# A change to a kernel

A Trainium2 kernel in raw Bass. Each change is traced through the code before it is run; then its result is given, and at the end why.

## The inputs

From the reference program:

~~~python
D_MODEL = 2048
BATCH = 1
SEQ = 256
DEPTH = 1
GLA_HEADS = 4
GLA_DK = 128
GLA_DV = 256
GLA_RANK = 16
GLA_GATE_TEMP = 16.0
GLA_CHUNK = 64
GLA_K = GLA_HEADS * GLA_DK
GLA_V = GLA_HEADS * GLA_DV
MOBA_HEADS = 8
MOBA_HD = 128
MOBA_W = MOBA_HEADS * MOBA_HD
MOBA_BLOCK = 256
MOBA_TOPK = 3
MOBA_QCHUNK = 32
IN_SIZES = (GLA_K, GLA_K, GLA_V, GLA_V, GLA_RANK, MOBA_W, MOBA_W, MOBA_W, D_MODEL, D_MODEL)
IN_WIDTH = sum(IN_SIZES)
FFN_DIM = 5632
CONV_WIDTH = 3
N_MOD = 6
EPS = 1e-6
kernel_name = "hybrid_gla_moba_convffn_block"
_drawn_inputs = setup_inputs
def setup_inputs(seed: int = 0) -> dict:
    key = jax.random.key(seed)
    ks = jax.random.split(key, 20)
    D, L = D_MODEL, DEPTH
    def w(k, shape, fan_in, s=1.0):
        return jax.random.normal(k, shape, jnp.float32) * (s * fan_in ** -0.5)
    def gain(k, shape):
        return 1.0 + 0.05 * jax.random.normal(k, shape, jnp.float32)
    return {
        "x": jax.random.normal(ks[0], (BATCH, SEQ, D), jnp.float32),
        "c": jax.random.normal(ks[1], (BATCH, D), jnp.float32),
        "w_ada": w(ks[2], (L, D, N_MOD * D), D, 0.5),
        "b_ada": 0.02 * jax.random.normal(ks[3], (L, N_MOD * D), jnp.float32),
        "g_pre_mix": gain(ks[4], (L, D)),
        "w_in": w(ks[5], (L, D, IN_WIDTH), D),
        "w_alpha_up": w(ks[6], (L, GLA_RANK, GLA_K), GLA_RANK),
        "b_alpha": 0.1 * jax.random.normal(ks[7], (L, GLA_K), jnp.float32),
        "g_gla_head": gain(ks[8], (L, GLA_DV)),
        "w_gla_out": w(ks[9], (L, GLA_V, D), GLA_V),
        "w_moba_out": w(ks[10], (L, MOBA_W, D), MOBA_W),
        "w_o": w(ks[11], (L, D, D), D),
        "g_post_mix": gain(ks[12], (L, D)),
        "g_pre_ffn": gain(ks[13], (L, D)),
        "w_up": w(ks[14], (L, D, 2 * FFN_DIM), D),
        "w_conv": w(ks[15], (L, CONV_WIDTH, 2 * FFN_DIM), CONV_WIDTH),
        "b_conv": 0.02 * jax.random.normal(ks[16], (L, 2 * FFN_DIM), jnp.float32),
        "w_down": w(ks[17], (L, FFN_DIM, D), FFN_DIM),
        "g_post_ffn": gain(ks[18], (L, D)),
    }
def setup_inputs(seed=0):
    import zlib
    import numpy as np
    out = dict(_drawn_inputs(seed))
    spreads = {}
    factors = {'b_alpha': 4.361,
     'g_gla_head': 4.412,
     'g_post_mix': 3.842,
     'g_pre_ffn': 2.85,
     'b_conv': 7.648,
     'g_post_ffn': 4.078}
    for name, (base, spread) in spreads.items():
        noise = np.random.default_rng([zlib.crc32(name.encode()), seed]).standard_normal(out[name].shape)
        drawn = base * np.exp(spread * noise) if base else spread * noise
        out[name] = __import__('jax').numpy.asarray(drawn.astype(out[name].dtype))
    for name, factor in factors.items():
        out[name] = (out[name] * factor).astype(out[name].dtype)
    return out
~~~

## The kernel

This version passes the check below. Parts that the changes do not touch are left out, as marked.

~~~python
import concourse.bass as bass
from concourse import mybir
from contextlib import ExitStack
F32 = mybir.dt.float32
F32R = mybir.dt.float32r
U8 = mybir.dt.uint8
ALU = mybir.AluOpType
ACT = mybir.ActivationFunctionType
AX = mybir.AxisListType
ds = bass.ds
P = 128
KB = 1024
def layer_kernel(nc, x, c, w_ada, b_ada, g_pre_mix, w_in, w_alpha_up, b_alpha, g_gla_head, w_gla_out,
                 w_moba_out, w_o, g_post_mix, g_pre_ffn, w_up, w_conv, b_conv, w_down, g_post_ffn, out):
    TOK, D = x.shape[1], x.shape[2]
    TT = TOK // P
    KT = D // P
    FFN = w_down.shape[1]
    FT = FFN // P
    RANK, GLA_K = w_alpha_up.shape[1], w_alpha_up.shape[2]
    DV = g_gla_head.shape[1]
    HEADS = GLA_K // P
    GLA_V = HEADS * DV
    MOBA_W = w_moba_out.shape[1]
    EPS = 1e-6
    SCALE = float(P) ** -0.5
    GATE_TEMP = 16.0
    CW = 2048
    C_GQ, C_GK, C_GV = 0, GLA_K, 2 * GLA_K
    C_GR = C_GV + GLA_V
    C_LOW = C_GR + GLA_V
    C_MQ = C_LOW + RANK
    C_MK, C_MV = C_MQ + MOBA_W, C_MQ + 2 * MOBA_W
    C_GA = C_MQ + 3 * MOBA_W
# ... lines 35 to 41 stand in the diff
    W_UP = W_WO + KT
    W_DOWN = W_UP + 4 * UP_ITERS
    GATE_CB = [list(range(8)), list(range(7, -1, -1))] * 2
    GATE_PAIR = [[0, 1, 2, 0, 1, 2, 0, 1], [1, 0, 2, 1, 0, 2, 1, 0]] * 2
    def gate_at(w):
        q, s = divmod(w if w < W_LOW else w - 1, 8)
        return q, s
    def gate_copied(q, s):
        return (q == 0 and s < 5) or (q == 1 and s < 3)
    def gate_stays(q, s):
        return q < 3 and s > 4
    def copies_through(q, s):
        return sum(gate_copied(a, b) for a in range(4) for b in range(8) if (a, b) <= (q, s))
    def adds_through(q, s):
        return sum(not gate_copied(a, b) and not gate_stays(a, b) for a in range(4) for b in range(8) if (a, b) <= (q, s))
    WIDE_FROM, WIDE_TO = 8, 68
    def unit_slot(u):
        return (2, 3, 0, 1)[u % 4] if WIDE_FROM <= u < WIDE_TO else u % 2
    def unit_fills(u):
        return sum(unit_slot(v) == unit_slot(u) for v in range(u + 1))
    def last_in_slot(u):
        return max((v for v in range(u) if unit_slot(v) == unit_slot(u)), default=-1)
    UNITS_3 = {25: 1, 26: 1, 27: 1, 28: 2, 29: 2, 30: 2, 31: 2, 32: 1}
    UNITS_H = [2, 1, 1, 1, 1, 1, 1, 2, 2, 2, 2, 2]
    UNITS_L = [2, 1, 1, 1, 1, 1, 1, 2, 2, 1, 0, 0]
    UNITS_M = [1] * 13 + [2] + [1] * 2
    assert sum(UNITS_3.values()) + (HEADS - 1) * sum(UNITS_H) + sum(UNITS_L) + sum(UNITS_M) == 6 * KT
    M_SH1, M_SC1, M_GT1, M_SH2, M_SC2, M_GT2 = range(6)
    PART_COL = [M_SH2 * D, M_SH2 * D + 1024, M_SC2 * D, M_SC2 * D + 1024, M_GT1 * D, M_GT1 * D + 1024, M_GT2 * D, M_GT2 * D + 1024]
    MERGE = [(0, 0, 0), (0, 1, 0), (1, 0, 0), (0, 0, 1), (1, 1, 0), (0, 1, 1), (1, 0, 1), (1, 1, 1),
# ... lines 72 to 83 left out
    with ctx:
        base = -(-nc.sbuf_base // 64) * 64
        def at(name, kb, shape, dt=F32):
            return nc.alloc_sbuf_tensor_at(name, [P] + shape, dt, offset=base + int(kb * KB))
        def sem(name):
            return ctx.enter_context(nc.semaphore(name))
        raw = at("raw", 0, [4, CW])
        lo = at("lo", 0, [4, CW], F32R)
        hi = at("hi", 32, [4, CW], F32R)
        hT = at("hT", 64, [KT, 2 * TOK], F32R)
        xT = at("xT", 64, [KT, 2 * TOK])
        og_om = at("og_om", 64, [16, 2 * TOK], F32R)
        yo = at("yo", 64, [TT, D])
        junk3 = at("junk3", 80, [4, 512])
        NCOL = 96 + 66 + 352
        cols = at("cols", 96, [NCOL])
        ident = at("ident", 98.25, [P])
        ones = at("ones", 98.75, [P])
        mods = at("mods", 99.25, [6, KT])
        ccol = at("ccol", 99.625, [KT])
        scol = at("scol", 99.6875, [KT])
        stat = at("stat", 99.75, [48])
        eps = at("eps", 99.9375, [1])
        modsf = mods[:, :, :].rearrange("p m k -> p (m k)")
        GA = at("GA", 100, [2, TT, D])
        junk = at("junk", 100, [D])
        yt = at("yt", 100, [TT, D])
        h32b = at("h32b", 116, [4, 4, P])
        junk2 = at("junk2", 124, [4, 512])
        diag = at("diag", 204.5, [TT, P])
        G2 = at("G2", 100, [D])
        cv = at("cv", 108, [2, TOK])
        ub = at("ub", 110, [2, TOK])
        up = at("up", 112, [2, TOK + 2])
        asp = at("asp", 116, [4, 2 * TOK], F32R)
        xn = at("xn", 132, [TT, D])
        zabs = at("zabs", 132, [TT, GLA_K])
        zmin = at("zmin", 136, [TT, GLA_K])
# ... lines 122 to 127 stand in the diff
        ada2 = at("ada2", 140, [2, 1024])
        ada = at("ada", 148, [2, 1024])
        maskf = at("maskf", 156, [8, P])
        acc_a = at("acc_a", 156, [1024])
        adar = at("adar", 160, [8, 1024])
        h32 = at("h32", 192, [4, TOK])
        rows = at("rows", 196, [6, P])
# ... lines 135 to 141 stand in the diff
        ot = at("ot", 171.5, [2, TOK])
        C = at("C", 173.5, [P])
        ssb = at("ssb", 175.5, [2, 2 * TOK])
        pT = at("pT", 179.5, [2, 3 * P])
        qk = at("qk", 182.5, [2, TOK])
        grt = at("grt", 184.5, [2, TOK])
        tg = at("tg", 186.5, [2, TOK])
        mqk = at("mqk", 188.5, [2, 2, TOK])
        vmv = at("vmv", 192.5, [TT, 512])
        tmp = at("tmp", 196.5, [2, 2, TOK])
        acc_b = at("acc_b", 200.5, [1024])
        causal = at("causal", 204.5, [2 * TOK])
        mask8 = at("mask8", 206.5, [8, P], U8)
        side8 = at("side8", 207.5, [2, P], U8)
        mT = at("mT", 160, [KT, 2 * TOK], F32R)
        G1 = at("G1", 192, [D])
        aT = at("aT", 160, [FT, TOK])
        ps = ctx.enter_context(nc.psum_tensor("ps", [P, 8, 512], F32))
        COL_PRE1, COL_PRE2, COL_GH, COL_CONV = 96, 128, 160, 162
        COL_CB = COL_CONV + 3 * 2 * FT
        def sems(names):
            return [sem(n) for n in names.split()]
        c_in, x_in, rows_in, gate_in, xr_in, bias_in, g1_in, g2_in = sems("c_in x_in rows_in gate_in xr_in bias_in g1_in g2_in")
        arr = sems("arr0 arr1 arr2 arr3")
        unit_in = sems("unit_in0 unit_in1 unit_in2 unit_in3 unit_in4 unit_in5 unit_in6 unit_in7")
        ada_in = sems("ada_in0 ada_in1 ada_in2 ada_in3")
        hi_done, lo_done, used = sems("hi_done lo_done used")
        pool_step, dve_step, act_step, conv_step = sems("pool_step dve_step act_step conv_step")
        unit_done, ada_used, acc_zero, mod_done, mods_ready, part_read = sems(
            "unit_done ada_used acc_zero mod_done mods_ready part_read")
# ... lines 172 to 176 left out
        low_x, low_ready, z_done, z_abs, z_ln, la_ready, tri_done, bT_ready = sems(
            "low_x low_ready z_done z_abs z_ln la_ready tri_done bT_ready")
# ... lines 179 to 225 left out
        def _(sp):
            def fill(w, dst, src):
                sp.dma_start(dst, src).then_inc(arr[w % 4], 16)
            def grid(w, n):
                return raw[:, w % 4, :].rearrange("p (k n) -> p k n", n=n)
# ... lines 231 to 234 left out
            def load_head(I, n):
                w = W_HEAD + HEAD_N * I + n
                if n < 2:
                    dst = raw[:, w % 4, :].rearrange("p (k two n) -> p k two n", two=2, n=P)
# ... lines 239 to 245 left out
            def load_row(w, src, kt):
                for j in range(2):
                    fill(w, raw[:, w % 4, 1024 * j:1024 * (j + 1)], src[:, kt, 1024 * j:1024 * (j + 1)])
# ... lines 249 to 257 left out
            for w in range(W_HEAD):
                if w >= 4:
                    sp.wait_ge(used, w - 3)
                if w == W_LOW:
# ... lines 262 to 293 left out
            with sp.Fori(0, FT // 4) as i:
                for n in range(4):
                    w = W_DOWN + n
                    sp.wait_ge(used, 4 * i + w - 3)
                    for j in range(2):
                        fill(w, raw[:, w % 4, 1024 * j:1024 * (j + 1)], wdn[:, ds(4 * i + n, 1), 1024 * j:1024 * (j + 1)])
# ... lines 300 to 307 left out
        def _(pool):
# ... lines 309 to 341 left out
            made(pool.memset(tri_back[:, :], 1.0 / GATE_TEMP))
            made(pool.affine_select(out=tri_back[:, :], in_=tri_back[:, :], compare_op=ALU.is_ge, fill=0.0, base=0,
                                    pattern=[[-1, P]], channel_multiplier=1))
            for u in range(8 * KT):
# ... lines 346 to 354 left out
                if u == 6 * KT + 2:
# ... lines 356 to 358 left out
                    pool.tensor_copy(hi[:, W_UP % 4, :], raw[:, W_UP % 4, :]).then_inc(hi_done, 1)
# ... lines 360 to 369 left out
        def _(act):
            steps = [0]
            def link(ins):
                steps[0] += 1
                ins.then_inc(act_step, 1)
                act.wait_ge(act_step, steps[0])
            def split_hi(w):
                act.wait_ge(arr[w % 4], fills(w))
                act.activation(hi[:, w % 4, :], raw[:, w % 4, :], ACT.Copy).then_inc(hi_done, 1)
# ... lines 379 to 389 left out
            act.dma_start(walpha[0:RANK, :], w_alpha_up[0]).then_inc(gate_in, 16)
            act.dma_start(walpha[RANK:RANK + 1, :], b_alpha).then_inc(gate_in, 16)
# ... lines 392 to 398 left out
            act.activation(cols[:, 0:426], ps[:, 0, 0:426], ACT.Copy).then_inc(cols_read, 1)
            act.activation(cols[:, 426:NCOL], ps[:, 1, 0:NCOL - 426], ACT.Copy).then_inc(cols_read, 1)
            act.wait_ge(cols_read, 1)
            act.activation(cols[:, COL_GH:COL_GH + 2], cols[:, COL_GH:COL_GH + 2], ACT.Copy, scale=0.5).then_inc(cols_read, 1)
            act.wait_ge(dve_step, 1)
            for tt in range(TT):
                act.activation(xn[:, tt, :], xn[:, tt, :], ACT.Copy, scale=stat[:, 2 + tt:3 + tt]).then_inc(xn_ready, 1)
            for b in range(8):
                act.wait_ge(xt_done, b + 1)
                two = ps[:, (b + 2) % 8, :].rearrange("p (k t) -> p k t", k=2)
                act.activation(xT[:, 2 * b:2 * b + 2, TOK:TOK + P], two[:, :, 0:P], ACT.Copy)
                act.activation(xT[:, 2 * b:2 * b + 2, TOK + P:], two[:, :, P:2 * P][:, :, ::-1], ACT.Copy).then_inc(xt_read, 1)
            def h_part(q):
                act.wait_ge(mods_ready, q + 1)
                act.wait_ge(h_ready, 2 * q)
                for j in range(2):
                    k = 4 * q + j
                    ins = act.activation(h32[:, j, :], xT[:, k, TOK:], ACT.Identity,
                                         bias=mods[:, M_SH1, k:k + 1], scale=mods[:, M_SC1, k:k + 1])
                ins.then_inc(h_act, 1)
                act.wait_ge(h_act, q)
                act.activation(hT[:, 4 * q:4 * q + 2, 0:TOK], h32[:, 0:2, :], ACT.Copy).then_inc(h_hi, 1)
                act.wait_ge(h_dve, q)
                act.activation(hT[:, 4 * q + 2:4 * q + 4, 0:TOK], h32[:, 2:4, :], ACT.Copy).then_inc(h_hi, 1)
            for w in range(3):
                split_hi(w)
            def gate_out(w):
                q, s = gate_at(w)
                if w != W_LOW and gate_copied(q, s):
                    cb, pair = GATE_CB[q][s], GATE_PAIR[q][s]
                    act.wait_ge(used, w + 1)
                    act.activation(GA[:, cb // 4, :, 512 * (cb % 4):512 * (cb % 4 + 1)], ps[:, 2 * pair:2 * pair + 2, :],
                                   ACT.Copy).then_inc(gate_copy, 1)
            for w in range(W_HEAD):
                if 0 < w < W_LOW:
                    gate_out(w - 1)
                if w < W_LOW and w % 8 == 6:
                    h_part(w // 8 + 1)
                split_hi(w + 3)
# ... lines 438 to 443 stand in the diff
                    act.wait_ge(z_abs, 1)
                    link(act.activation(zabs[:, :, :], zabs[:, :, :], ACT.Exp, scale=-1.0))
                    act.activation(zabs[:, :, :], zabs[:, :, :], ACT.Ln, bias=1.0).then_inc(z_ln, 1)
            def tail(prev, n):
                if n == 0:
                    for hd in range(2):
                        act.wait_ge(pt_done, 2 * prev + hd + 1)
                        act.activation(pT[:, hd, :], ps[:, 6 + hd, 0:3 * P], ACT.Copy).then_inc(ptc_done, 1)
                    act.wait_ge(evac, 5 * prev + 5)
                    act.activation(tg[:, :, :], grt[:, :, :], ACT.Tanh, scale=0.5).then_inc(tanh_done, 1)
                if n == 2:
                    t = om_tile(2 * prev)
                    act.wait_ge(pv_done, prev + 1)
                    if om_tile(2 * prev) >= 8:
                        act.wait_ge(ada_used, WIDE_TO)
                    act.activation(oo[:, t:t + 2, :], ps[:, 6:8, 0:TOK], ACT.Copy).then_inc(om_f, 1)
            def token_major(prev):
                act.wait_ge(rr_ready, prev + 1)
                for t in range(TT):
                    act.activation(ot[:, t, :], ps[:, 4, DV * t:DV * (t + 1)], ACT.Copy, scale=stat[:, 14 + t:15 + t]).then_inc(ot_done, 1)
            def branch_hi(chunk):
                cs = slice(4 * chunk, 4 * chunk + 4)
                act.activation(og_om[:, cs, 0:TOK], oo[:, cs, :], ACT.Copy).then_inc(oo_hi, 1)
            for I in range(HEADS):
                for n in range(HEAD_N):
                    w = W_HEAD + HEAD_N * I + n
                    if I and n == 0:
                        token_major(I - 1)
                    if I == HEADS - 1 and n == HEAD_N - 1:
# ... lines 473 to 477 left out
                    if n in (1, 3, 5, 9, 11):
# ... lines 479 to 481 left out
                        if g == 0:
                            if I:
                                act.wait_ge(evac, 5 * I - 1)
                            act.activation(tmp[:, 0, 0, :], ps[:, b, TOK:], ACT.Copy, scale=SCALE).then_inc(cross, 1)
                            act.activation(tmp[:, 0, 1, :], ps[:, b + 1, TOK:], ACT.Copy).then_inc(cross, 1)
                        elif g == 3:
                            act.activation(vmv[:, :, :], ps[:, b:b + 2, :], ACT.Copy).then_inc(vm_evac, 1)
                        else:
# ... lines 490 to 492 left out
                            act.activation(tmp[:, slot, :, :], ps[:, b:b + 2, TOK:], ACT.Copy).then_inc(cross, 1)
# ... lines 494 to 496 left out
                    if n == 3:
                        act.wait_ge(gram_done, 9 * I + 2)
                        act.activation(A[:, 1, :], ps[:, 5, 0:P], ACT.Copy).then_inc(a01_done, 1)
# ... lines 500 to 522 left out
            def merged_hi(cb):
# ... lines 524 to 526 left out
                act.activation(mT[:, 4 * cb:4 * cb + 4, 0:P], four[:, :, 0:P], ACT.Copy)
                act.activation(mT[:, 4 * cb:4 * cb + 4, P:TOK], four[:, :, P:TOK][:, :, ::-1], ACT.Copy).then_inc(mt_hi, 1)
# ... lines 529 to 566 left out
            def h2_round(b):
# ... lines 568 to 572 left out
                act.activation(hT[:, k0:k0 + 4, P * tt:P * (tt + 1)], h32b[:, slot, :, :], ACT.Copy).then_inc(h2_hi, 1)
# ... lines 574 to 609 left out
            def up_tasks(i, g, slots):
# ... lines 611 to 613 left out
                act.activation(cv[:, :, :], ps[:, 2 * g:2 * g + 2, TOK:], ACT.Copy).then_inc(cross5, 1)
# ... lines 615 to 622 left out
            def act_hi(kt, k):
                act.activation(asp[:, k, 0:TOK], aT[:, ds(kt, 1), :], ACT.Copy).then_inc(a_hi, 1)
            def up_pass(i, last=False, tasks=(1, 3)):
                for n in range(4):
# ... lines 627 to 633 left out
                    act.activation(hi[:, w % 4, :], raw[:, w % 4, :], ACT.Copy).then_inc(hi_done, 1)
            up_pass(0, tasks=(2, 3))
            with act.Fori(1, UP_ITERS - 1) as i:
                up_pass(i)
            up_pass(UP_ITERS - 1, True)
            def down_step(i, n, split):
                w = W_DOWN + n
                act.wait_ge(used, 4 * i + w + 1)
                act_hi(4 * i + n + 4, n)
                if split:
                    act.wait_ge(arr[(w + 3) % 4], 32 * i + fills(w + 3))
                    act.activation(hi[:, (w + 3) % 4, :], raw[:, (w + 3) % 4, :], ACT.Copy).then_inc(hi_done, 1)
            with act.Fori(0, FT // 4 - 1) as i:
                for n in range(4):
                    down_step(i, n, True)
            split_hi(W_DOWN + FT - 1)
            for tt in range(TT):
                for b in range(4):
                    y_square(1, tt, b)
                y_root(1, tt)
        @block.vector
        def _(dve):
            steps = [0]
            def link(ins, wait=True):
                ins.then_inc(dve_step, 1)
                steps[0] += 1
                if wait:
                    linked()
                return steps[0]
            def linked(k=None):
# ... lines 664 to 669 stand in the diff
                dve.wait_ge(unit_in[u % 8], 16 * (u // 8) + 16)
                a = acc0[:, q % 2, :, :].rearrange("p m n -> p (m n)")
                if t == 0:
                    ins = dve.tensor_scalar(a, adar[:, u % 8, :], scol[:, 0:1], None, ALU.mult)
                else:
                    dve.wait_ge(unit_done, u)
                    ins = dve.scalar_tensor_tensor(a, adar[:, u % 8, :], scol[:, t:t + 1], a, ALU.mult, ALU.add)
                ins.then_inc(unit_done, 1)
            ada_count = [0]
            def ada_unit():
                u = ada_count[0]
                ada_count[0] += 1
                part, t = divmod(u, KT)
                acc = acc_b if part in (1, 3, 5) else acc_a
                dve.wait_ge(ada_in[unit_slot(u)], 16 * unit_fills(u))
                if t == 0 and part < 4:
                    if part >= 2:
                        dve.wait_ge(mod_done, 4 + part - 1)
                    ins = dve.tensor_scalar(acc[:, :], unit_buffer(u), scol[:, 0:1], None, ALU.mult)
                else:
                    if t == 0:
                        dve.wait_ge(bias_in, 16 * (part - 3))
                    dve.wait_ge(ada_used, u)
                    ins = dve.scalar_tensor_tensor(acc[:, :], unit_buffer(u), scol[:, t:t + 1], acc[:, :], ALU.mult, ALU.add)
                ins.then_inc(ada_used, 1)
            def zero_acc(part):
                dve.memset((acc_b if part == 5 else acc_a)[:, :], 0.0).then_inc(acc_zero, 1)
            def shift_and_scale(q):
                qs = slice(4 * q, 4 * q + 4)
                dve.wait_ge(mod_done, q + 1)
                link(dve.tensor_tensor(mods[:, M_SH1:M_SC1 + 1, qs], ps[:, 6, 8 * q:8 * q + 8].rearrange("p (m k) -> p m k", m=2),
                                       cols[:, 0:2 * KT].rearrange("p (m k) -> p m k", m=2)[:, :, qs], ALU.add))
                dve.scalar_tensor_tensor(mods[:, M_SC1, qs], mods[:, M_SC1, qs], 1.0, cols[:, COL_PRE1 + 4 * q:COL_PRE1 + 4 * q + 4],
                                         ALU.add, ALU.mult).then_inc(mods_ready, 1)
                dve.wait_ge(mods_ready, q + 1)
            def h_scale(q):
                for j in range(2, 4):
                    k = 4 * q + j
                    ins = dve.tensor_scalar(h32[:, j, :], xT[:, k, TOK:], mods[:, M_SC1, k:k + 1], mods[:, M_SH1, k:k + 1], ALU.mult, ALU.add)
                ins.then_inc(h_dve, 1)
            def h_lo(q):
                for j in range(2):
                    ks = slice(4 * q + 2 * j, 4 * q + 2 * j + 2)
                    dve.wait_ge(h_hi, 2 * q + j - 1)
                    dve.tensor_tensor(hT[:, ks, TOK:], h32[:, 2 * j:2 * j + 2, :], hT[:, ks, 0:TOK].bitcast(F32), ALU.subtract).then_inc(h_ready, 1)
# ... lines 715 to 719 left out
            link(dve.reciprocal(stat[:, 2:4], stat[:, 2:4]))
# ... lines 721 to 724 left out
            def first_h(j):
                for k in (2 * j, 2 * j + 1):
                    ins = dve.tensor_scalar(h32[:, k, :], xT[:, k, TOK:], mods[:, M_SC1, k:k + 1], mods[:, M_SH1, k:k + 1], ALU.mult, ALU.add)
                link(ins)
                ks = slice(2 * j, 2 * j + 2)
                link(dve.tensor_copy(hT[:, ks, 0:TOK], h32[:, ks, :]))
                dve.tensor_tensor(hT[:, ks, TOK:], h32[:, ks, :], hT[:, ks, 0:TOK].bitcast(F32), ALU.subtract).then_inc(h_ready, 1)
# ... lines 732 to 741 left out
            def spread(t, offset, step, p, last=1):
                half = 2 ** (p - 1)
                return bass.AP(tensor=t.tensor, offset=t.offset + offset, ap=[list(t.ap[0]), [step, 2], [2 * half, P // (2 * half)], [last, half]])
            def level_decay(I, p):
                v, e = bT[:, I, :], eb[:, p % 2, :]
                if p >= 2:
                    dve.wait_ge(level_ready, 8 * I + p - 1)
                if p == 0:
                    dve.tensor_tensor(e[:, 0:P], v[:, P - 1:P].to_broadcast([P, P]), v[:, 0:P], ALU.subtract)
                    last = dve.tensor_copy(e[:, P:2 * P], v[:, P:2 * P])
                else:
                    half = 2 ** (p - 1)
                    dve.tensor_tensor(spread(e, 0, half, p), spread(v, half - 1, P + 1, p, 0), spread(v, 0, P + half, p), ALU.subtract)
                    last = dve.tensor_tensor(spread(e, P, half, p), spread(v, P, half - P, p), spread(v, P + half, -P - 1, p, 0), ALU.subtract)
                last.then_inc(e_ready, 1)
            def first_decays(I):
                level_decay(I, 0)
                level_decay(I, 1)
            def gate_out(w):
                q, s = gate_at(w)
                if w != W_LOW and not gate_copied(q, s) and not gate_stays(q, s):
                    cb, pair = GATE_CB[q][s], GATE_PAIR[q][s]
                    g = GA[:, cb // 4, :, 512 * (cb % 4):512 * (cb % 4 + 1)]
                    dve.wait_ge(used, w + 1)
                    dve.wait_ge(gate_copy, copies_through(min(q, 1), 7))
                    dve.tensor_tensor(g, g, ps[:, 2 * pair:2 * pair + 2, :], ALU.add).then_inc(gate_add, 1)
            LAST_UNITS = (4, 12, 20)
            for w in range(W_HEAD):
                q, s = gate_at(w)
                if w > W_LOW:
# ... lines 772 to 779 stand in the diff
                    shift_and_scale(q + 1)
                    h_scale(q + 1)
                    h_lo(q + 1)
                for _k in range(4 if w in LAST_UNITS else 0 if w - 1 in LAST_UNITS else 2):
                    if next_unit < 4 * KT:
                        head_unit(next_unit)
                        next_unit += 1
                if w in LAST_UNITS:
                    gate_out(w)
                split_lo(w + 3)
                if w == W_LOW:
                    dve.wait_ge(pool_step, 24)
                    dve.tensor_copy(mask8[:, 0, :], maskf[:, 0, :])
                    dve.tensor_tensor(mask8[:, 1:8, :], maskf[:, 1:8, :], maskf[:, 0:7, :], ALU.subtract)
                    link(dve.tensor_scalar(side8[:, :, :], causal[:, :].rearrange("p (t k) -> p t k", t=TT)[:, :, 0:P], 0.0, None, ALU.is_lt))
                if w == W_LOW + 3:
                    dve.wait_ge(z_abs, 1)
                    link(dve.tensor_scalar(zmin[:, :, :], ps[:, 6:8, :], 0.0, None, ALU.min))
                    dve.wait_ge(z_ln, 1)
                    dve.tensor_tensor(loga[:, :, :], zmin[:, :, :], zabs[:, :, :], ALU.subtract).then_inc(la_ready, 1)
                if w == W_LOW + 7:
                    dve.wait_ge(tri_done, 1)
                    dve.tensor_copy(bT[:, :, :].rearrange("p h t -> p (h t)"), ps[:, 6:8, :].rearrange("p b n -> p (b n)")).then_inc(bT_ready, 1)
                    dve.wait_ge(bT_ready, 1)
                    dve.memset(C[:, :], 0.0).then_inc(a_done, 1)
                    first_decays(0)
                for k in range(UNITS_3.get(w, 0)):
                    ada_unit()
            def level_operands(I, p):
                e, m = eb[:, p % 2, :], Mb[:, p % 2, :]
# ... lines 810 to 835 left out
            def evacuate(I, g, dst):
# ... lines 837 to 839 left out
                dve.tensor_tensor(dst, ps[:, b:b + 2, 0:TOK], tmp[:, slot, :, :], ALU.add).then_inc(evac, 1)
            def tail(prev, n):
                if n == 1:
                    dve.wait_ge(tanh_done, prev + 1)
                    link(dve.scalar_tensor_tensor(tg[:, :, :], tg[:, :, :], 1.0, grt[:, :, :], ALU.add, ALU.mult), wait=False)
# ... lines 845 to 851 left out
            def branch_lo(chunk):
                cs = slice(4 * chunk, 4 * chunk + 4)
                dve.wait_ge(oo_hi, chunk + 1)
                dve.tensor_tensor(og_om[:, cs, TOK:], oo[:, cs, :], og_om[:, cs, 0:TOK].bitcast(F32), ALU.subtract).then_inc(oo_ready, 1)
            for I in range(HEADS):
                for n in range(HEAD_N):
# ... lines 858 to 860 left out
                    if n == 1:
                        b = 2 * group_pair(I, 0)
                        dve.wait_ge(cross, 5 * I + 1)
                        dve.scalar_tensor_tensor(qk[:, 0, :], ps[:, b, 0:TOK], SCALE, tmp[:, 0, 0, :],
                                                 ALU.mult, ALU.add).then_inc(evac, 1)
                        dve.wait_ge(cross, 5 * I + 2)
                        dve.tensor_tensor(qk[:, 1, :], ps[:, b + 1, 0:TOK], tmp[:, 0, 1, :], ALU.add).then_inc(evac, 1)
# ... lines 868 to 870 left out
                    if n == 9:
                        for hd in range(2):
                            dve.wait_ge(qk_done, 2 * I + hd + 1)
                            link(dve.tensor_tensor(ssb[:, hd, 0:3 * P], ps[:, 6 + hd, 0:3 * P], causal[:, 0:3 * P], ALU.add))
                            for qt in range(TT):
                                link(dve.reduce_max(stat[:, 16 + 2 * hd + qt:17 + 2 * hd + qt], ssb[:, hd, score_cols(qt)], AX.X),
                                     wait=hd == 1 and qt == 1)
                        dve.tensor_scalar(stat[:, 20:24], stat[:, 16:20], -SCALE, None, ALU.mult).then_inc(nb_ready, 1)
                    if n == 2:
                        a_zero = link(dve.memset(A[:, 0:3:2, :], 0.0), wait=False)
                    if 3 <= n <= 10:
# ... lines 882 to 886 left out
                        if n == 10:
                            dve.wait_ge(p_ready, 4 * I + 4)
                            link(dve.reciprocal(stat[:, 28:32], stat[:, 24:28]), wait=False)
# ... lines 890 to 921 left out
            def merged(cb):
# ... lines 923 to 928 left out
                dve.tensor_tensor(GA[:, 0, :, cs], GA[:, 0, :, cs], GA[:, 1, :, cs], ALU.add).then_inc(m_done, 1)
            def merged_lo(cb):
# ... lines 931 to 933 left out
                dve.tensor_tensor(mT[:, 4 * cb:4 * cb + 4, TOK:TOK + P], four[:, :, 0:P],
                                  mT[:, 4 * cb:4 * cb + 4, 0:P].bitcast(F32), ALU.subtract)
                dve.tensor_tensor(mT[:, 4 * cb:4 * cb + 4, TOK + P:], four[:, :, P:TOK][:, :, ::-1],
                                  mT[:, 4 * cb:4 * cb + 4, P:TOK].bitcast(F32), ALU.subtract).then_inc(mt_ready, 1)
# ... lines 938 to 958 left out
            for kt in range(KT - 3):
# ... lines 960 to 967 left out
                if kt == 4:
                    link(dve.tensor_tensor(mods[:, M_SH2:M_GT2, :], mods[:, M_SH2:M_GT2, :],
                                           cols[:, M_SH2 * KT:5 * KT].rearrange("p (m k) -> p m k", m=2), ALU.add))
                    dve.scalar_tensor_tensor(mods[:, M_SC2, :], mods[:, M_SC2, :], 1.0, cols[:, COL_PRE2:COL_PRE2 + KT],
                                             ALU.add, ALU.mult).then_inc(mods_ready, 1)
# ... lines 973 to 975 left out
            def y_factor(branch, tt):
                dve.wait_ge(ysqrt, TT * branch + tt + 1)
                link(dve.reciprocal(stat[:, 4 + tt:5 + tt], stat[:, 4 + tt:5 + tt]))
# ... lines 979 to 983 left out
            def mixed(dst, gated_y_, tt, cs):
                return dve.scalar_tensor_tensor(dst[:, tt, cs], gated_y_[:, tt, cs], stat[:, 4 + tt:5 + tt], x2[:, tt, cs],
                                                ALU.mult, ALU.add)
            def token_scale(tt):
                dve.wait_ge(xsqrt, tt + 2)
                link(dve.reciprocal(stat[:, 6 + tt:7 + tt], stat[:, 6 + tt:7 + tt]))
                dve.tensor_scalar(diag[:, tt, :], ident[:, :], stat[:, 6 + tt:7 + tt], None, ALU.mult).then_inc(diag_ready, 1)
            def h2_scale(b, js):
# ... lines 992 to 995 left out
                for j in js:
                    ins = dve.tensor_scalar(h32b[:, slot, j, :], ps[:, bank, P * j:P * (j + 1)], mods[:, M_SC2, k0 + j:k0 + j + 1],
                                            mods[:, M_SH2, k0 + j:k0 + j + 1], ALU.mult, ALU.add)
                if js[-1] == 3:
                    ins.then_inc(h2_dve, 1)
            def h2_lo(b):
                k0, tt, bank, slot = h2_place(b)
                dve.wait_ge(h2_hi, H2_HI.index(b) + 1)
                dve.tensor_tensor(hT[:, k0:k0 + 4, TOK + P * tt:TOK + P * (tt + 1)], h32b[:, slot, :, :],
                                  hT[:, k0:k0 + 4, P * tt:P * (tt + 1)].bitcast(F32), ALU.subtract).then_inc(h2_ready, 1)
# ... lines 1006 to 1042 left out
            link(dve.memset(up[:, :, 0:2], 0.0))
            linked()
            def act_lo(kt, k):
                dve.wait_ge(a_hi, kt + 1)
                dve.tensor_tensor(asp[:, k, TOK:], aT[:, ds(kt, 1), :], asp[:, k, 0:TOK].bitcast(F32), ALU.subtract).then_inc(a_ready, 1)
            def row_unit(part, first, i, s):
# ... lines 1049 to 1052 left out
                dve.scalar_tensor_tensor(acc_a[:, :], ada[:, s, :], scol[:, ds(2 * i + (s - 2 * first), 1)], acc_a[:, :],
                                         ALU.mult, ALU.add).then_inc(ada_used, 1)
            def up_pass(i, last=False, row=None, sums=None, tasks=(1, 3)):
                for n in range(4):
# ... lines 1057 to 1059 left out
                    if n in tasks:
# ... lines 1061 to 1063 left out
                        dve.tensor_tensor(up[:, :, 2:], ps[:, 2 * g:2 * g + 2, 0:TOK], cv[:, :, :], ALU.add).then_inc(up_ready, 1)
                        for ct in range(2):
                            f = 2 * i + FT * g + ct
                            dve.wait_ge(cb_done, 2 * q + ct + 1)
                            dve.scalar_tensor_tensor(cv[:, ct, :], up[:, ct, 1:TOK + 1], cols[:, ds(f + COL_CONV + 2 * FT, 1)],
                                                     cv[:, ct, :], ALU.mult, ALU.add).then_inc(conv_step, 1)
                        dve.wait_ge(conv_step, 4 * i + 2 * g + 2)
                        dst = cv if g else ub
                        for ct in range(2):
                            f = 2 * i + FT * g + ct
                            ins = dve.scalar_tensor_tensor(dst[:, ct, :], up[:, ct, 0:TOK], cols[:, ds(f + COL_CONV, 1)],
                                                           cv[:, ct, :], ALU.mult, ALU.add)
# ... lines 1076 to 1081 left out
                    dve.tensor_tensor(lo[:, k, :], raw[:, k, :], hi[:, k, :].bitcast(F32), ALU.subtract).then_inc(lo_done, 1)
# ... lines 1083 to 1098 left out
            with dve.Fori(0, FT // 4 - 1) as i:
                for n in range(4):
# ... lines 1101 to 1103 left out
                    dve.tensor_tensor(lo[:, k, :], raw[:, k, :], hi[:, k, :].bitcast(F32), ALU.subtract).then_inc(lo_done, 1)
# ... lines 1105 to 1120 left out
        def _(pe):
            def mm(out_, lhsT, rhs, start=True, stop=True):
                return pe.matmul(out_, lhsT, rhs, start=start, stop=stop)
            def weights_still(k, acts, k0, kn, bank, remainders, before=None):
                for j in range(8):
                    if before:
                        before(k0 + j)
                    for ct in range(2):
                        mm(ps[:, bank + ct, :], hi[:, k, 256 * j + P * ct:256 * j + P * (ct + 1)], acts[:, k0 + j, :], k0 + j == 0, False)
                pe.wait_ge(lo_done, remainders)
                for j in range(8):
                    for ct in range(2):
                        ins = mm(ps[:, bank + ct, TOK:], lo[:, k, 256 * j + P * ct:256 * j + P * (ct + 1)], acts[:, k0 + j, 0:TOK],
                                 False, k0 + j == kn - 1)
                return ins
            def tokens_still(k, acts, k0, bank, first, last, remainders, before=None):
                for j in range(4):
                    if before:
                        before(k0 + j)
                    for tt in range(TT):
                        w_hi = hi[:, k, 512 * j:512 * (j + 1)]
                        mm(ps[:, bank + tt, :], acts[:, k0 + j, P * tt:P * (tt + 1)], w_hi, first and j == 0, False)
                        mm(ps[:, bank + tt, :], acts[:, k0 + j, TOK + P * tt:TOK + P * (tt + 1)], w_hi, False, False)
                pe.wait_ge(lo_done, remainders)
                for j in range(4):
                    for tt in range(TT):
                        ins = mm(ps[:, bank + tt, :], acts[:, k0 + j, P * tt:P * (tt + 1)], lo[:, k, 512 * j:512 * (j + 1)], False, last and j == 3)
                return ins
            def one_row_tile(k, acts, first, last_, tt, remainders, blocks=range(4)):
                a_hi_, a_lo_ = acts[:, P * tt:P * (tt + 1)], acts[:, TOK + P * tt:TOK + P * (tt + 1)]
                for b in blocks:
                    mm(ps[:, 4 * tt + b, :], a_hi_, hi[:, k, 512 * b:512 * (b + 1)], first, False)
                    mm(ps[:, 4 * tt + b, :], a_lo_, hi[:, k, 512 * b:512 * (b + 1)], False, False)
                pe.wait_ge(lo_done, remainders)
                for b in blocks:
                    ins = mm(ps[:, 4 * tt + b, :], a_hi_, lo[:, k, 512 * b:512 * (b + 1)], False, last_)
                return ins
            def last_four(b, w0, acts, k0, freed):
                cs = slice(512 * b, 512 * (b + 1))
                for j in range(4):
                    k = (w0 + j) % 4
                    a_hi_, a_lo_ = acts[:, k0 + j, P:2 * P], acts[:, k0 + j, TOK + P:TOK + 2 * P]
                    mm(ps[:, 4 + b, :], a_hi_, hi[:, k, cs], False, False)
                    mm(ps[:, 4 + b, :], a_lo_, hi[:, k, cs], False, False)
                    ins = mm(ps[:, 4 + b, :], a_hi_, lo[:, k, cs], False, j == 3)
# ... lines 1166 to 1172 left out
            nc_ = 2 * FT
            for j in range(3):
                pe.transpose(ps[:, 0, COL_CONV + nc_ * j:COL_CONV + nc_ * (j + 1)], rows[0:nc_, 2 + j, :], ident[0:nc_, 0:nc_])
            pe.transpose(ps[:, 1, 0:nc_], rows[0:nc_, 5, :], ident[0:nc_, 0:nc_]).then_inc(colsT, 1)
            pe.wait_ge(xn_ready, TT)
            for b in range(8):
                if b == 6:
                    pe.wait_ge(cols_read, 2)
                for j in range(2):
                    for tt in range(TT):
                        k = 2 * b + j
                        ins = pe.transpose(ps[:, (b + 2) % 8, TOK * j + P * tt:TOK * j + P * (tt + 1)], xn[:, tt, P * k:P * (k + 1)], ident[:, :])
                ins.then_inc(xt_done, 1)
            def spare(n):
                for j in range(n):
                    mm(ps[:, 7, :], ident[:, :], xn[:, 0, 512 * j:512 * (j + 1)])
            def first_sums(q):
                pe.wait_ge(unit_done, KT * q + KT)
                for j in range(8):
                    ins = mm(ps[:, 6, 8 * q + j:8 * q + j + 1], acc0[:, q % 2, j // 4, P * (j % 4):P * (j % 4 + 1)], ones[:, 0:1])
                ins.then_inc(mod_done, 1)
            pe.wait_ge(xt_read, 6)
            spare(1)
            for u in (KT - 3, KT - 2, KT - 1):
                pe.wait_ge(unit_done, u)
                spare(1)
            first_sums(0)
            spare(2)
            for w in range(W_HEAD):
# ... lines 1202 to 1214 stand in the diff
                if s >= 3:
                    if gate_copied(q, s - 3):
                        pe.wait_ge(gate_copy, copies_through(q, s - 3))
                    else:
                        pe.wait_ge(gate_add, adds_through(q, s - 3))
                pe.wait_ge(hi_done, w + 1)
                def h_is_ready(k):
                    if k % 2 == 0:
                        pe.wait_ge(h_ready, k // 2 + 1)
                tokens_still(w % 4, hT, 4 * q, 2 * GATE_PAIR[q][s], fresh, q == 3 or not gate_stays(q, s), w + 1,
                             h_is_ready if s == 0 else None).then_inc(used, 1)
                if q < 3 and s == 6:
                    if q == 0:
                        pe.wait_ge(unit_done, 2 * KT - 1)
                        spare(1)
                    first_sums(q + 1)
                if w == W_LOW + 2:
                    pe.wait_ge(low_ready, 1)
                    pe.wait_ge(gate_in, 32)
                    for tt in range(TT):
                        ins = mm(ps[:, 6 + tt, :], galow[0:RANK + 1, P * tt:P * (tt + 1)], walpha[0:RANK + 1, :])
                    ins.then_inc(z_done, 1)
                if w == W_LOW + 6:
                    pe.wait_ge(la_ready, 1)
                    pe.wait_ge(pool_step, 26)
                    for h in range(HEADS):
                        for tt in range(TT):
                            col = TOK * (h % 2) + P * tt
                            ins = mm(ps[:, 6 + h // 2, col:col + P], loga[:, tt, P * h:P * (h + 1)], (tri_back if tt else tri)[:, :])
                    ins.then_inc(tri_done, 1)
            def gram(I, p):
                bank = 4 if p % 2 else 5
                pe.wait_ge(level_ready, 8 * I + p + 1)
                if p == 0:
                    if I:
                        pe.wait_ge(og_f, I)
                    mm(ps[:, 5, 0:P], Mb[:, 0, 0:P], Mb[:, 0, P:]).then_inc(gram_done, 1)
# ... lines 1252 to 1256 left out
                mm(ps[:, bank, 0:P], Mb[:, p % 2, 0:P], Mb[:, p % 2, P:]).then_inc(gram_done, 1)
            def causal_product(out_, values, weights):
                mm(out_, values[0], weights[:, 0:2 * P], True, False)
                return mm(out_[:, P:2 * P], values[1], weights[:, 2 * P:3 * P], False, True)
# ... lines 1261 to 1279 left out
            for I in range(HEADS):
                for n in range(HEAD_N):
# ... lines 1282 to 1293 left out
                    if g == 3:
                        tokens_still(w % 4, hT, 4 * (n - 6), b, n == 6, n == 9, w + 1).then_inc(used, 1)
                    else:
                        weights_still(w % 4, hT, 8 * (n % 2), KT, b, w + 1).then_inc(used, 1)
                    if I:
                        tail(I - 1, n)
                    if n == 3:
                        pe.wait_ge(evac, 5 * I + 2)
                        for t in range(TT):
                            ts = slice(P * t, P * (t + 1))
                            ins = mm(ps[:, 4, ts], qk[:, 1, ts], qk[:, 0, ts])
# ... lines 1305 to 1307 left out
                    if n == 5:
# ... lines 1309 to 1312 left out
                        for j in range(8):
                            ins = mm(ps[:, 6, j:j + 1], acc[:, P * j:P * (j + 1)], ones[:, 0:1])
                        ins.then_inc(mod_done, 1)
                    if n == 9:
                        pe.wait_ge(evac, 5 * I + 4)
                        pe.wait_ge(part_read, I + 1)
                        for hd in range(2):
                            for qt in range(TT):
                                ins = mm(ps[:, 6 + hd, score_cols(qt)], mqk[:, 0, hd, P * qt:P * (qt + 1)], mqk[:, 1, hd, 0:P * (qt + 1)])
                            ins.then_inc(qk_done, 1)
                    if n == 11:
                        pe.wait_ge(vm_evac, I + 1)
                        pe.wait_ge(a_done, I + 2)
                        mm(ps[:, 4, 0:DV], A[:, 0, :], vmv[:, 0, 0:DV])
                        mm(ps[:, 4, DV:2 * DV], A[:, 1, :], vmv[:, 0, 0:DV], True, False)
                        mm(ps[:, 4, DV:2 * DV], A[:, 2, :], vmv[:, 1, 0:DV], False, True).then_inc(av_done, 1)
# ... lines 1329 to 1360 left out
            def row_sums(acc, bank):
                for b in range(2):
                    ins = mm(ps[:, bank + b, :], ones[:, :], acc[:, 512 * b:512 * (b + 1)])
# ... lines 1364 to 1399 left out
            def scaled_T(b):
                k0, tt, bank, slot = h2_place(b)
                for j in range(4):
                    ins = mm(ps[:, bank, P * j:P * (j + 1)], x2[:, tt, P * (k0 + j):P * (k0 + j + 1)], diag[:, tt, :])
# ... lines 1404 to 1408 left out
            for j in range(12):
                mm(ps[:, h2_place(1)[2], :], mT[:, 0, 0:P], mT[:, 0, :])
# ... lines 1411 to 1417 left out
            def up_pass(i, sums=None, order=range(4)):
                for p_, n in enumerate(order):
# ... lines 1420 to 1423 left out
                    weights_still((W_UP + p_) % 4, hT, 8 * (n % 2), KT, 2 * g, 4 * i + W_UP + p_ + 1,
# ... lines 1425 to 1476 left out
~~~

## The check

Each version is built for the chip and then run in the instruction-level simulator with its race detector on. The run must end, and the outputs must be finite and agree with the reference within bounds. A version can fail by a data race, a semaphore race, a deadlock, NaN or inf, wrong values, a read of memory that it has not written, or a refusal by the build. The simulator fills memory that was never written with NaN and refuses most reads of bytes that still belong to an earlier tile.

## Change 1, to the kernel above

~~~diff
--- before.py
+++ after.py
@@ -35,7 +35,7 @@
     assert (TOK, D, TT, KT, DV, HEADS, GLA_V, MOBA_W) == (256, 2048, 2, 16, 256, 4, 1024, 1024)
     HEAD_N, MERGE_N = 12, 16
     UP_ITERS = FFN // 256
-    W_LOW = 24
+    W_LOW, LOW_AT = 24, 32
     W_HEAD = 33
     W_MERGE = W_HEAD + HEADS * HEAD_N
     W_WO = W_MERGE + MERGE_N
@@ -122,6 +122,7 @@
         loga = at("loga", 140, [TT, GLA_K])
         galow = at("galow", 144, [TOK])
         galow_x = at("galow_x", 145, [TOK])
+        galow_lo = at("galow_lo", 146, [TOK])
         oo = at("oo", 132, [16, TOK])
         x2 = at("x2", 132, [TT, D])
         acc0 = at("acc0", 148, [2, 2, 512])
@@ -135,7 +136,7 @@
         walpha = at("walpha", 199, [GLA_K])
         tri = at("tri", 203, [P])
         bT = at("bT", 160, [HEADS, TOK])
-        tri_back = at("tri_back", 146, [P])
+        tri_back = at("tri_back", 147, [P])
         eb = at("eb", 165, [2, TOK])
         Mb = at("Mb", 168, [2, TOK])
         A = at("A", 170, [3, P])
@@ -438,6 +439,7 @@
                 if w == W_LOW:
                     act.wait_ge(used, w + 1)
                     act.activation(galow_x[0:RANK, :], ps[0:RANK, 7, TOK:], ACT.Copy).then_inc(low_x, 1)
+                    act.activation(galow_lo[0:RANK, :], ps[LOW_AT:LOW_AT + RANK, 7, 0:TOK], ACT.Copy).then_inc(low_x, 1)
                 if w == W_LOW + 2:
                     act.wait_ge(z_done, 1)
                     act.activation(zabs[:, :, :], ps[:, 6:8, :], ACT.Abs).then_inc(z_abs, 1)
@@ -664,6 +666,11 @@
                 dve.wait_ge(dve_step, steps[0] if k is None else k)
             def split_lo(w):
                 dve.wait_ge(hi_done, w + 1)
+                if w == W_LOW:
+                    low_hi, low_raw = (t[:, w % 4, :].rearrange("p (k n) -> p k n", n=P) for t in (hi, raw))
+                    dve.tensor_tensor(low_hi[:, :, LOW_AT:LOW_AT + RANK], low_raw[:, :, 0:RANK],
+                                      low_hi[:, :, 0:RANK].bitcast(F32), ALU.subtract).then_inc(lo_done, 1)
+                    return
                 dve.tensor_tensor(lo[:, w % 4, :], raw[:, w % 4, :], hi[:, w % 4, :].bitcast(F32), ALU.subtract).then_inc(lo_done, 1)
             def head_unit(u):
                 q, t = divmod(u, KT)
@@ -772,8 +779,9 @@
                     gate_out(w)
                 if w == W_LOW:
                     link(dve.memset(galow[0:32, :], 1.0))
-                    dve.wait_ge(low_x, 1)
-                    dve.tensor_tensor(galow[0:RANK, :], ps[0:RANK, 7, 0:TOK], galow_x[0:RANK, :], ALU.add).then_inc(low_ready, 1)
+                    dve.wait_ge(low_x, 2)
+                    link(dve.tensor_tensor(galow[0:RANK, :], ps[0:RANK, 7, 0:TOK], galow_x[0:RANK, :], ALU.add))
+                    dve.tensor_tensor(galow[0:RANK, :], galow[0:RANK, :], galow_lo[0:RANK, :], ALU.add).then_inc(low_ready, 1)
                 if 0 < w < W_LOW and w - 1 not in LAST_UNITS:
                     gate_out(w - 1)
                 if q < 3 and s == 6:
@@ -1202,13 +1210,11 @@
                 q, s = gate_at(w)
                 if w == W_LOW:
                     pe.wait_ge(hi_done, w + 1)
+                    pe.wait_ge(lo_done, w + 1)
                     for k in range(KT):
                         if k >= 12 and k % 2 == 0:
                             pe.wait_ge(h_ready, k // 2 + 1)
-                        mm(ps[:, 7, :], hi[:, w % 4, P * k:P * (k + 1)], hT[:, k, :], k == 0, False)
-                    pe.wait_ge(lo_done, w + 1)
-                    for k in range(KT):
-                        ins = mm(ps[:, 7, TOK:], lo[:, w % 4, P * k:P * (k + 1)], hT[:, k, 0:TOK], False, k == KT - 1)
+                        ins = mm(ps[:, 7, :], hi[:, w % 4, P * k:P * (k + 1)], hT[:, k, :], k == 0, k == KT - 1)
                     ins.then_inc(used, 1)
                     continue
                 fresh = q == 0 or s >= 3
~~~

### Trace

1. Hunks in order.
- Constants: `W_LOW, LOW_AT = 24, 32`.
- Allocation: `galow_lo` at 146 KB, [256] fp32. `tri_back` moves from 146 to 147 KB.
- ACT at `w == W_LOW`: a second copy, from `ps[32:48, 7, 0:256]` to `galow_lo[0:16]`, with a second `low_x` increment.
- DVE `split_lo(24)`: the remainder goes into `hi` slot 0, columns 32..47 of each 128-block. `lo` slot 0 is not written. `lo_done` still gets one increment.
- DVE at `w == W_LOW`: `low_x` wait becomes 2, one linked add on `dve_step`, then a second add that gives `low_ready`.
- PE at `w == W_LOW`: waits `lo_done` 25 first; 16 matmuls to bank 7 instead of 32.

2. Arithmetic. `lhsT = hi[:, 0, 128k:128k+128]` has M = 128, so stationary column c lands on PSUM partition c. Columns 0..15 hold the rounded weight, columns 32..47 the remainder. The moving operand `hT[:, k, :]` has 512 columns: high part in 0..255, low part in 256..511.
Rows 0..15 give Whi·Hhi on the left and Whi·Hlo on the right. Rows 32..47 give Wlo·Hhi on the left. The old code added Wlo·Hhi into `ps[:, 7, TOK:]`, then summed left and right. The new sum is left + `galow_x` + `galow_lo`, the same three terms. Wlo·Hlo in rows 32..47 on the right is not read, and the old code never formed it.

3. Is the weight at columns 0..15 of each 128-block? The old PE slice `P * k:P * (k + 1)` with result rows `ps[0:RANK, ...]` fixes that layout, and `low_raw` uses `n=P`. Columns 16..31 and 48..127 feed only unread rows. An output row depends only on its own stationary column, so what they hold cannot reach the read rows.

4. Does `raw` still hold the weight when DVE subtracts? `raw` and `lo` both start at 0 KB, so the normal split is in place. For w=24 no `lo` write occurs. DVE reads raw columns 0..15 and hi columns 0..15 and writes hi columns 32..47: disjoint ranges. The output tile is F32R and the hi input is bitcast to F32, like the ordinary split. Both SBUF inputs start at partition 0, so the two-quadrant hang of the Trainium skill's VectorE page is not formed.

5. Is the write into `hi` ordered? ACT's `split_hi(24)` writes all 2048 columns and increments `hi_done`; DVE waits `hi_done` 25, so write-after-write is ordered. PE's read of slot 0 for w=20 ended before `used` 21, which gates fill 24. On the other side, PE waits `hi_done` 25 and `lo_done` 25 before the first matmul. Fill 28 waits `used >= w - 3 = 25`, which PE posts only after `lo_done` 25, so DVE's reads of raw precede the refill. `split_hi(28)` waits for that fill, so it cannot overwrite hi early.

6. Deadlock from the earlier `lo_done` wait? `split_lo(24)` runs in DVE trip w=21. It needs `split_hi(24)` in ACT trip 21, and fill 24 waits for `used` 21. DVE trips up to 21 wait on gate work with `used` at most 21. None needs PE's w=24. The later trips 22..24 are not needed for `lo_done` 25. At k=12 and 14 PE waits `h_ready` 7 and 8, made in DVE trip 22 after `mod_done` 4, which PE posts in its own trip 22. No cycle. For k below 12, h was already waited for in q=0..2.

7. Accumulation flags: start at k=0, stop at k=15, every matmul covers 512 columns of bank 7. The PSUM skill page clears bits over the bank and written quadrants; all matmuls cover the same 128 partitions, so the group is whole. Gate pairs 0..2 use banks 0..5, and `first_sums` uses bank 6.

8. Bank 7 readers. ACT waits `used` 25, then performs both reads. DVE waits `low_x` 2, so both ACT reads have finished before DVE reads `ps[0:16, 7, 0:256]`: no collision in quadrant 0. PE writes bank 7 next at w=26 after `low_ready` 1, posted after the linked PSUM read. All `low_x` increments shown come from ACT and the printed wait needs both, so no partial count matters.
The ACT input starts at PSUM partition 32, a quadrant start, with 16 partitions; the output is fp32 SBUF from partition 0. ScalarE may read PSUM. The Trainium skill names no rule requiring equal start partitions of input and output.

9. DVE chain. `link(memset)` completes, then `link(add)` completes, then the in-place add. Row 16 keeps 1.0 for the bias. PE waits `low_ready` 1, now on the last add. The extra `dve_step` increment is counted in `steps[0]`, so DVE's own waits adjust. Could another engine use a literal `dve_step` count after this point? The printed one is `act.wait_ge(dve_step, 1)`, long before. Others may be in left-out lines; nothing printed shows one.

10. Bytes. `galow_lo` is 1024 bytes: 146..147 KB. `tri_back` is 512 bytes: 147..147.5. `galow_x` ends at 146 and `acc0` starts at 148. Overlapping older or later names are `xn` (132..148), `ada2` (140..148), `oo` and `x2`.
`galow_lo` is written by ACT after it has waited `xt_done` 8, so the transposes of xn have been read. Its only reader precedes `low_ready`, hence z, loga and `tri_done`. The second `ada2` buffer, 144..148, contained the old `tri_back` and contains the new one, so the guard for that whole buffer covers both. Its printed filler is left out. `oo` tiles 8 and up wait `ada_used` 68.

11. Does moving `tri_back` need a later transpose? Inside xn row tt=1 (140..148), the old place is columns 1536..1663, k=12, read in round b=6. The new place is columns 1792..1919, k=14, read in round b=7. Pool's `memset` is thus safe only if its wait covers `xt_done` 8 rather than 7. That wait is in the left-out lines 309..341, so no fault is shown. PE reads `tri_back` by name after `pool_step` 26, and the number of Pool steps is unchanged. `spare` reads only xn tt=0, columns below 1024, which end at 136 KB.

12. Weighing. No printed line yields a race, a cycle, an illegal operand or a wrong term. The riskiest new access is the remainder written into `hi` slot 0; it is closed by `dve.wait_ge(hi_done, w + 1)` before it and `pe.wait_ge(lo_done, w + 1)` after it. What remains is Pool's unseen guard for the moved `tri_back` and any unseen literal `dve_step` wait. The forecast is that the version passes.

Verdict before the run: it passes the check (chance of passing: 86 in 100).

### Result

The version passed the check.

## Why change 1 passed

A near version failed with a data race:

~~~text
RaceCondition: Single-core race (core 0)
WRITE(galow_lo_82) without proper synchronization with prior op WRITE(tri_back_96) which is Pool instruction #31, but this WRITE is only synchronized with Pool instructions through #9.
Prior Instruction I-791 :  PL TensorScalarAffineSelect wait:S[pool_step]>=25 out=[dt.float32@tri_back_96_set:[[128, 128], [1, 128]]] in=[R[Pool_zero], dt.float32@tri_back_96_set:[[128, 128], [1, 128]]] base=0 pattern=[[-1, 128]] channel_multiplier=1 compare_op=AluOpType.is_ge fill_value=nan  update:S[pool_step]++1
[cut]
~~~

From that version to this one:

~~~diff
--- before.py
+++ after.py
@@ -137,5 +137,5 @@
         tri = at("tri", 203, [P])
         bT = at("bT", 160, [HEADS, TOK])
-        tri_back = at("tri_back", 146, [P])
+        tri_back = at("tri_back", 147, [P])
         eb = at("eb", 165, [2, TOK])
         Mb = at("Mb", 168, [2, TOK])
~~~

The change adds `galow_lo`, 1024 bytes per partition at 146..147 KB, exactly where `tri_back` (512 bytes) stood. The place that could most easily have broken is this overlap, and `tri_back = at("tri_back", 147, [P])` keeps it right: the two buffers are then 146..147 and 147..147.5 KB, below `acc0` at 148.

The near version left `tri_back` at 146. Its message names the pair: the write of `galow_lo`, which is ACT's copy from PSUM, and Pool's `affine_select` on `tri_back`, instruction #31, while the ACT write is synchronized with Pool only through #9. Before its `galow_lo` copy ACT waits for `used`, which says nothing of Pool's step 26. PE's `pe.wait_ge(pool_step, 26)` and DVE's `dve.wait_ge(pool_step, 24)` come after that copy. So one write could destroy the other: rows 0..15 of the triangular mask, or the low-rank remainder before DVE adds it (that damage is not run).

The deciding rule comes from the message: two writes to the same bytes on different engines need an ordering. In the passing version the bytes differ, so none is needed. The remainder in `hi` slot 0 is held by `hi_done` before the write and `lo_done` before the matmuls.

The trace in hindsight. The forecast was right. Step 10 decided it, with `galow_lo` at "146..147 KB" and `tri_back` at "147..147.5". Its numbers recount correctly, as do step 11's k=12 and k=14. Step 12 ranks the write into `hi` slot 0 as riskiest, while the near version broke at the overlap that step 10 had closed. Steps 9, 10 and 11 rested partly on left-out lines: other waits on `dve_step`, the filler of `ada2`, and Pool's guard before the moved `tri_back`. The pass settles these for the simulator only; a chip run is not run.

To carry over. When a new buffer is placed at a hand-chosen SBUF offset, add up its bytes against every neighbour, including constants another engine builds early, and where ranges overlap look for a wait that orders the later writer after both the writer and the last reader of the earlier buffer.
